# A change to a kernel

A Trainium2 kernel in raw Bass. Each change is traced through the code before it is run; then its result is given, and at the end why.

## The inputs

From the reference program:

~~~python
D_MODEL = 1024
BATCH = 1
SEQ = 256
DEPTH = 1
DEC_BATCH = 8
DEC_SEQ = 1
PAST_LEN = 1024
PAGE_SIZE = 128
GDN_HEADS = 8
GDN_DK = 64
GDN_DV = 64
GDN_CONV = 4
GDN_CHUNK = 64
GDN_QKV = 2 * GDN_HEADS * GDN_DK + GDN_HEADS * GDN_DV
DSA_HEADS = 8
DSA_KV_HEADS = 4
DSA_DH = 64
IDX_HEADS = 4
IDX_DIM = 64
TOPK_MAX = 256
Q_BLOCK = 128
MEM_LEN = 256
MEM_HEADS = 4
MEM_DH = 128
N_BRANCH = 3
BRANCH_W = 512
N_EXPERTS = 32
TOP_K = 4
D_FF = 1024
SWIGLU_LIMIT = 7.0
SWIGLU_ALPHA = 1.702
MOE_BLOCK = 128
EPS = 1e-6
SPLITS = (GDN_QKV, GDN_HEADS * GDN_DV, GDN_HEADS, GDN_HEADS,
          DSA_HEADS * DSA_DH, DSA_KV_HEADS * DSA_DH, DSA_KV_HEADS * DSA_DH,
          IDX_HEADS * IDX_DIM, IDX_DIM, IDX_HEADS,
          MEM_HEADS * MEM_DH, N_BRANCH * D_MODEL)
D_IN = sum(SPLITS)
kernel_name = "hybrid_gdn_dsa_mem_moe_step"
F32 = jnp.float32
gather_rows = jax.vmap(_rows)
~~~

The reference program's inputs, by name, type and shape:

~~~text
x_prompt: float32 [1, 256, 1024]
x_sample: float32 [8, 1, 1024]
cache_k: float32 [1, 80, 128, 4, 64]
cache_v: float32 [1, 80, 128, 4, 64]
cache_k_idx: float32 [1, 80, 128, 64]
cache_mem_k: float32 [1, 8, 256, 4, 128]
cache_mem_v: float32 [1, 8, 256, 4, 128]
state_gdn: float32 [1, 8, 8, 64, 64]
state_conv: float32 [1, 8, 3, 1536]
page_table: int32 [8, 8]
mem_prompt: float32 [1, 256, 1024]
norm_attn: float32 [1, 1024]
w_in: float32 [1, 1024, 6996]
conv_w: float32 [1, 4, 1536]
gdn_a_log: float32 [1, 8]
gdn_dt_bias: float32 [1, 8]
gdn_norm: float32 [1, 64]
norm_mem: float32 [1, 1024]
w_mem_kv: float32 [1, 1024, 1024]
w_branch: float32 [1, 3, 512, 1024]
w_out: float32 [1, 1024, 1024]
norm_ffn: float32 [1, 1024]
w_router: float32 [1, 1024, 32]
b_router: float32 [1, 32]
w_gate_up: float32 [1, 32, 1024, 2048]
b_gate_up: float32 [1, 32, 2048]
w_down: float32 [1, 32, 1024, 1024]
b_down: float32 [1, 32, 1024]
norm_final: float32 [1024]
~~~

## The kernel

This version passes the check below. Parts that the changes do not touch are left out, as marked.

~~~python
from contextlib import ExitStack
import concourse.bass as bass
from concourse import mybir
F32 = mybir.dt.float32
I32 = mybir.dt.int32
ALU = mybir.AluOpType
ACT = mybir.ActivationFunctionType
AX = mybir.AxisListType.X
P = 128
D = 1024
KD = D // P
NP, NS = 256, 8
NT = NP + NS
TOK = [(0, P), (P, P), (NP, NS)]
PAST, PAGE, NPAGES, NPOOL = 1024, 128, 8, 80
L = PAST + 1
NEG = -1e30
TAKEN = -3e38
# ... lines 19 to 26 stand in the diff
C_QKV, C_Z, C_B, C_A, C_DQ, C_DK, C_IQ, C_IK, C_IW, C_MQ, C_G = (
    0, 1536, 2048, 2056, 2064, 2576, 3088, 3344, 3408, 3412, 3924)
# ... lines 29 to 34 left out
RING_END = CHUNKS * 2048
PT0 = RING_END
HT0 = PT0 + NTILES * NT
# ... lines 38 to 43 stand in the diff
        ("sv_ps", 1), ("xT_ps", 8), ("memT_ps", 8), ("sidx_scores", 1), ("iw_ps", 1), ("sc8_ps", 1),
        ("iscore_ps", 2), ("mkT_ps", 4), ("tok_ps", 3), ("PTm_ps", 1), ("smv_step", 8),
        ("s64_ps", 1), ("PT64_ps", 1), ("sv_step", 8), ("cstate_ps", 1), ("crow_ps", 1),
# ... lines 47 to 53 stand in the diff
        ("smk_ready", 16), ("sm_exp", 1), ("sk_ready", 32), ("sa_exp", 1), ("csig_ready", 12),
        ("softplus_ready", 1), ("qksq_ready", 8), ("qkroot_ready", 8), ("eG_ready", 1),
        ("EG_ready", 4), ("gam_ready", 2), ("osq_ready", 4), ("oroot_ready", 4), ("root2_ready", 3),
        ("h2T_ready", 8), ("pexp_ready", 3), ("root3_ready", 3),
# ... lines 58 to 77 left out
def program(nc, x_prompt, x_sample, cache_k, cache_v, cache_k_idx, cache_mem_k, cache_mem_v,
# ... lines 79 to 84 left out
    with ctx:
        A = ctx.enter_context(nc.sbuf_tensor("arena", [P, ARENA], F32))
        def sb(name, cols, dt=F32):
            return ctx.enter_context(nc.sbuf_tensor(name, [P, cols], dt))
        sems = {}
        def S(name):
            if name in SHARED:
                name = SHARED[name][0]
            if name not in sems:
                sems[name] = ctx.enter_context(nc.semaphore(name))
            return sems[name]
        def after(name, count):
            return S(name), SHARED[name][1] + count
        def area(at, *shape):
            n = 1
            for s in shape:
                n *= s
            v = A[:, at:at + n]
            if len(shape) == 2:
                v = v.rearrange("p (a b) -> p a b", a=shape[0])
            if len(shape) == 3:
                v = v.rearrange("p (a b c) -> p a b c", a=shape[0], b=shape[1])
            return v
        bank = [ctx.enter_context(nc.psum_tensor(f"bank{i}", [P, 512], F32)) for i in range(8)]
        ident = sb("ident", P)
        blockones = sb("blockones", P)
        ones = sb("ones", P)
        before = sb("before", P)
# ... lines 113 to 115 left out
        strict = sb("strict", 64)
        level = sb("level", 6 * 64)
        headsel = sb("headsel", 512)
        seq64 = sb("seq64", 64)
# ... lines 120 to 126 stand in the diff
        svec = area(KT0, P)
        svT = sb("svT", 64)
        gnorm = sb("gnorm", 1)
        alog = sb("alog", 2)
# ... lines 131 to 185 left out
        X = area(Z0 + 7168, 2, 512)
# ... lines 187 to 206 left out
        acc = area(Z0 + 2112, 3, 1024)
        sgate = area(Z0 + 5184, 2, NT)
        gmul = area(Z0 + 5712, 2, NT)
# ... lines 210 to 237 stand in the diff
        npass = sb("npass", 4, I32)
        cntf = sb("cntf", 8)
        ring = area(0, CHUNKS, 2048)
        block = ctx.enter_context(nc.Block())
        def w_cols(w, c0, n):
            return w.rearrange("(k p) n -> p k n", p=P)[:, :, c0:c0 + n]
        pieces = [("idx", w_cols(w_in[0], C_IQ, 324), 324), ("dkv", w_cols(w_in[0], C_DK, 512), 512),
                  ("dq", w_cols(w_in[0], C_DQ, 512), 512), ("mq", w_cols(w_in[0], C_MQ, 512), 512),
                  ("mkw", w_cols(w_mem_kv[0], 0, 512), 512), ("mvw", w_cols(w_mem_kv[0], 512, 512), 512),
# ... lines 247 to 254 stand in the diff
            i = index[name]
            w = pieces[i][2]
# ... lines 257 to 259 left out
        def wait_piece(eng, name):
            i = index[name]
            eng.wait_ge(S(f"slot{i % RING_SLOTS}_loaded"), 16 * (i // RING_SLOTS + 1))
# ... lines 263 to 274 left out
        def wait_unit(eng, n):
            per = 16 * NPAGES
            got = sum(32 if units[m][0][0] == "m" else per for m in range(n % 3, n + 1, 3))
            eng.wait_ge(S(f"kv{n % 3}_loaded"), got)
# ... lines 279 to 298 left out
        def _(sp):
            sp.dma_start(xraw[:, 0:2, :], x_prompt[0].rearrange("(a p) d -> p a d", p=P)).then_inc(S("x_loaded"), 16)
            sp.dma_start(xraw[0:NS, 2, :], x_sample.rearrange("b o d -> (b o) d")).then_inc(S("x_loaded"), 16)
            sp.dma_start(memraw, mem_prompt[0].rearrange("(a p) d -> p a d", p=P)).then_inc(S("x_loaded"), 16)
            for i, (name, src, w) in enumerate(pieces):
                if i >= RING_SLOTS:
                    old = pieces[i - RING_SLOTS][0]
                    if old in n_proj:
                        sp.wait_ge(S("proj_done"), n_proj[old])
                    else:
                        sp.wait_ge(S("br_ps"), 8 * int(old[-2 if old[0] == "g" else -1]) + (4 if old[0] == "g" and old[-1] == "0" else 8))
                done = S(f"slot{i % RING_SLOTS}_loaded")
                if name[0:2] == "br":
                    src = w_branch[0, int(name[2])]
                    if name != "br1":
                        sp.dma_start(piece_view(name), src.rearrange("(c p) n -> p c n", p=P)).then_inc(done, 16)
                    else:
                        rows = src.rearrange("(t u j d) n -> u d t j n", t=2, u=2, j=2)
                        for u in range(2):
                            for t in range(2):
                                ins = sp.dma_start(piece_view(name)[u * 64:u * 64 + 64, 2 * t:2 * t + 2, :], rows[u][:, t])
# ... lines 320 to 343 stand in the diff
            sp.wait_ge(S("out_written"), 32)
        @block.gpsimd
        def _(pool):
            n = [0]
            def link(ins):
                n[0] += 1
                ins.then_inc(S("pool_done"), 1)
                pool.wait_ge(S("pool_done"), n[0])
# ... lines 352 to 367 left out
            pool.sem_inc(S("ident_ready"), 1)
# ... lines 369 to 405 left out
            pool.sem_inc(S("consts_ready"), 1)
# ... lines 407 to 434 left out
            pool.wait_ge(*after("sv_step", NS))
# ... lines 436 to 453 left out
            pool.dma_start(acc[:, 0:2, :], x_prompt[0].rearrange("(a p) d -> p a d", p=P)).then_inc(S("xagain_loaded"), 16)
            pool.dma_start(acc[0:NS, 2, :], x_sample.rearrange("b o d -> (b o) d")).then_inc(S("xagain_loaded"), 16)
            pool.dma_start(gffn, norm_ffn[0].partition_broadcast(P)).then_inc(S("moe_small"), 16)
# ... lines 457 to 464 stand in the diff
        def _(act):
            n = [0]
            def link(ins):
                n[0] += 1
                ins.then_inc(S("act_done"), 1)
                act.wait_ge(S("act_done"), n[0])
            def signal(ins, name):
                ins.then_inc(S(name), 1)
# ... lines 473 to 479 left out
            act.sem_inc(S("root_ready"), 1)
# ... lines 481 to 516 left out
            for dst_p, dst_s, t in ((k_prompt, k_sample, ktok), (v_prompt, v_sample, vtok)):
                act.dma_start(dst_p[0, 0].rearrange("(a p) h d -> p a (h d)", p=P), t[:, 0:2, :]).then_inc(S("act_stored"), 16)
                act.dma_start(dst_s[0].rearrange("b o h d -> (b o) (h d)"), t[0:NS, 2, :]).then_inc(S("act_stored"), 16)
            act.dma_start(kidx_prompt[0, 0].rearrange("(a p) d -> p a d", p=P), iktok[:, 0:2, :]).then_inc(S("act_stored"), 16)
            act.dma_start(kidx_sample[0].rearrange("b o d -> (b o) d"), iktok[0:NS, 2, :]).then_inc(S("act_stored"), 16)
# ... lines 522 to 590 left out
            for j, (c0, w) in enumerate(TOK):
                act.wait_ge(*after("x1_ready", 2 * (j + 1)))
                link(act.activation(sqs2[0:w, :], acc[0:w, j, :], ACT.Square, accum_out=ssq[0:w, j:j + 1]))
                signal(act.activation(rinv[0:w, j:j + 1], ssq[0:w, j:j + 1], ACT.Sqrt, bias=eps[0:w, :], scale=1.0 / D), "root2_ready")
            for k in range(KD):
                act.wait_ge(*after("h2T_ps", k + 1))
# ... lines 597 to 621 stand in the diff
                signal(act.activation(rinv[0:w, j:j + 1], ssq[0:w, j:j + 1], ACT.Sqrt, bias=eps[0:w, :], scale=1.0 / D), "root3_ready")
            act.wait_ge(S("act_stored"), 16 * 8)
        @block.tensor
        def _(pe):
            def mm(out, lhsT, rhs, start=True, stop=True, **kw):
                return pe.matmul(out, lhsT, rhs, start=start, stop=stop, **kw)
            def tr(out, in_, m):
                return pe.transpose(out, in_, ident[0:m, 0:m])
            pe.wait_ge(S("ident_ready"), 1)
            pe.wait_ge(S("small_loaded"), 112)
            tr(bank[7][:, 0:64], svec[0:64, :], 64).then_inc(S("sv_ps"), 1)
# ... lines 633 to 709 left out
            for a, (c0, w) in enumerate(TOK):
# ... lines 711 to 715 left out
                tr(bank[7][0:w, 0:64], proj[0:64, IK, c0:c0 + w], 64).then_inc(S("tok_ps"), 1)
# ... lines 717 to 781 left out
            def key_scores(m):
                b, t, hf = m // 4, (m // 2) % 2, m % 2
# ... lines 784 to 786 left out
                mm(bank[6 + hf][0:64, :], QdT[:, b * 2 + t, :], ktbuf[(16 + m) % 3], m < 2, False).then_inc(S("sk_used"), 1)
            for m in range(32):
                b, t, hf = m // 4, (m // 2) % 2, m % 2
# ... lines 790 to 823 left out
            tr(bank[1][0:8, 0:64], pnew[0:64, :], 64).then_inc(S("PT64_ps"), 1)
# ... lines 825 to 877 left out
            for a in range(2):
                for h in range(8):
                    r = slice((h % 2) * 64, (h % 2) * 64 + 64)
                    for nn in range(2):
                        cs = slice(a * P + nn * 64, a * P + nn * 64 + 64)
                        o = slice(nn * 64, nn * 64 + 64)
                        half = slice((h // 2) * 64, (h // 2) * 64 + 64)
# ... lines 885 to 986 left out
            for nb in range(3):
                wait_piece(pe, f"br{nb}")
                wb = piece_view(f"br{nb}")
                for d in range(KD):
                    hf = d // 4
                    if d % 4 == 0:
                        wait_piece(pe, f"g{nb}{hf}")
# ... lines 994 to 1006 left out
            for hf in range(2):
                wait_piece(pe, f"wo{hf}")
# ... lines 1009 to 1015 left out
            for k in range(KD):
                if k >= 4:
                    pe.wait_ge(*after("h2T_ready", k - 3))
                for j, (c0, w) in enumerate(TOK):
# ... lines 1020 to 1033 stand in the diff
            mm(bank[6][:, NE:2 * NE], ones[:, :], sel[:, 0, :], False, True)
            mm(bank[6][0:NS, 2 * NE:3 * NE], before[0:NS, 0:NS], sel[0:NS, 2, :], True, False)
            mm(bank[6][0:NS, 2 * NE:3 * NE], ones[:, 0:NS], sel[:, 0, :], False, False)
            mm(bank[6][0:NS, 2 * NE:3 * NE], ones[:, 0:NS], sel[:, 1, :], False, True)
            mm(bank[6][0:1, 3 * NE:4 * NE], ones[:, 0:1], sel[:, 0, :], True, False)
            mm(bank[6][0:1, 3 * NE:4 * NE], ones[:, 0:1], sel[:, 1, :], False, False)
# ... lines 1040 to 1046 stand in the diff
            for j, (c0, w) in enumerate(TOK):
                for hf in range(2):
                    if i >= 2:
                        pe.wait_ge(*after("bd_added", i - 1))
                    mm(bank[i % 2][0:w, :], probT[0:NE, c0:c0 + w], bdn[0:NE, hf * 512:(hf + 1) * 512]).then_inc(S("bd_ps"), 1)
                    i += 1
# ... lines 1053 to 1106 stand in the diff
            def link(ins):
                n[0] += 1
                ins.then_inc(S("ve_done"), 1)
                ve.wait_ge(S("ve_done"), n[0])
            def signal(ins, name):
                ins.then_inc(S(name), 1)
            def bc(ap, *shape):
                return ap.to_broadcast(list(shape))
# ... lines 1115 to 1125 left out
                signal(ve.tensor_scalar(hT[:, k, :], bank[k][:, 0:NT], svT[:, k:k + 1], None, ALU.mult), "hT_ready")
            for k in range(KD):
# ... lines 1128 to 1134 stand in the diff
            for l in range(6):
                link(ve.tensor_scalar(lv_i[:, :], xc_i[:, :], l, None, ALU.logical_shift_right))
                link(ve.tensor_scalar(level[:, l * 64:(l + 1) * 64], lv_i[:, :], 1, None, ALU.is_equal))
# ... lines 1138 to 1140 left out
            for i in range(4):
                s0 = (i % 2) * 64
                for h in range(2):
                    at = Z0 + 9216 + i
# ... lines 1145 to 1159 left out
            for a in range(2):
                ve.wait_ge(*after("iscore_ps", a + 1))
                for i in range(4):
# ... lines 1163 to 1167 left out
                    if i == 3:
                        ve.sem_inc(S("iscore_read"), 1)
# ... lines 1170 to 1183 left out
            def scale(i):
# ... lines 1185 to 1216 left out
            for h in range(4):
                at = Z0 + 4096 + h * 33
# ... lines 1219 to 1224 left out
            for t in range(2):
                for u in range(2):
                    for j in range(2):
                        at = Z0 + 3072 + t * 64 + 4 * t + 2 * u + j
# ... lines 1229 to 1268 left out
            ve.sem_inc(S("so_read"), 3)
# ... lines 1270 to 1277 left out
            ve.sem_inc(S("crow_ready"), 1)
# ... lines 1279 to 1329 left out
            for a in range(2):
                for w, cols in ((0, Gcols), (1, becols)):
# ... lines 1332 to 1335 left out
                    if w == 0:
# ... lines 1337 to 1339 left out
                        ve.sem_inc(S("row_read"), 1)
                        signal(ve.tensor_tensor(g3, g3, incl[:, :].unsqueeze(1).to_broadcast([P, 8, 64]), ALU.add), "gdiff_ready")
                    else:
# ... lines 1343 to 1345 left out
                        ve.sem_inc(S("row_read"), 1)
# ... lines 1347 to 1460 left out
            for hf in range(2):
                for j, (c0, w) in enumerate(TOK):
                    ve.wait_ge(S("x1_ps"), hf * 3 + j + 1)
                    link(ve.tensor_tensor(acc[0:w, j, hf * 512:(hf + 1) * 512], acc[0:w, j, hf * 512:(hf + 1) * 512],
                                          bank[hf * 3 + j][0:w, :], ALU.add))
            ve.sem_inc(S("x1_ready"), 6)
# ... lines 1467 to 1473 stand in the diff
                ve.wait_ge(*after("logit_ps", 3))
                lg = logit[0:w, j, :]
                link(ve.tensor_tensor(lg, bank[4][0:w, j * NE:(j + 1) * NE], brt[0:w, :], ALU.add))
# ... lines 1477 to 1482 left out
                link(ve.tensor_scalar(cntf[0:w, 5:6], cntf[0:w, 4:5], -1.0, float(TOPK), ALU.mult, ALU.add))
                link(ve.tensor_tensor_scan(cum, ones[0:w, 0:NE], eq, 0.0, ALU.mult, ALU.add))
                link(ve.tensor_scalar(cum, cum, cntf[0:w, 5:6], None, ALU.is_le))
                link(ve.tensor_tensor(eq, eq, cum, ALU.mult))
# ... lines 1487 to 1503 stand in the diff
            link(ve.reduce_sum(cntf[0:1, 6:7], cntf[0:1, 1:MAX_PASSES], AX))
            signal(ve.tensor_scalar(npass[0:1, 0:1], cntf[0:1, 6:7], 1.0, None, ALU.add), "passes_known")
            ve.wait_ge(*after("probT_ps", 1))
            signal(ve.tensor_copy(probT[0:NE, :], bank[7][0:NE, 0:NT]), "probT_ready")
            i = 0
            for j, (c0, w) in enumerate(TOK):
                for hf in range(2):
                    ve.wait_ge(*after("bd_ps", i + 1))
                    signal(ve.tensor_tensor(acc[0:w, j, hf * 512:(hf + 1) * 512], acc[0:w, j, hf * 512:(hf + 1) * 512],
                                            bank[i % 2][0:w, :], ALU.add), "bd_added")
                    i += 1
# ... lines 1515 to 1575 stand in the diff
                ve.wait_ge(*after("root3_ready", j + 1))
                link(ve.reciprocal(rinv[0:w, j:j + 1], rinv[0:w, j:j + 1]))
                signal(ve.scalar_tensor_tensor(out=acc[0:w, j, :], in0=acc[0:w, j, :], scalar=rinv[0:w, j:j + 1], in1=gfin[0:w, :],
# ... lines 1579 to 1602 left out
~~~

## The check

Each version is built for the chip and then run in the instruction-level simulator with its race detector on. The run must end, and the outputs must be finite and agree with the reference within bounds. A version can fail by a data race, a semaphore race, a deadlock, NaN or inf, wrong values, a read of memory that it has not written, or a refusal by the build. The simulator fills memory that was never written with NaN and refuses most reads of bytes that still belong to an earlier tile. The race detector takes semaphore waits and drains, with what follows from them, as order. Queue order serves between TensorE's matmuls and transposes, except in the row-tile case below; on another engine it does not order a compute instruction's write after an earlier compute instruction's read, whatever the distance. It also counts as data races, when nothing orders them, two engines on one PSUM bank and 32-partition quadrant, reads included; two matmuls from different row tiles of one tiling mode into one bank and quadrant; and two Pool instructions in which different Q7 cores both read or both write the same 16 partitions, the cores being counted from each operand's start partition. A wait on an engine's compute instruction covers its earlier compute instructions. Most reads of SBUF or PSUM bytes last written under another tensor's name are refused, padding included.

## Change 1, to the kernel above

~~~diff
--- before.py
+++ after.py
@@ -19,8 +19,9 @@
 EPS = 1e-6
 NE, TOPK, FF = 32, 4, 1024
 SLOTS = 64
-PAIRS = NE // 2
+HALF = FF // 2
 CHUNKS = 12
+DN = CHUNKS - KD
 LIMIT, ALPHA = 7.0, 1.702
 TOP_PROMPT, TOP_SAMPLE = 64, 256
 MAX_PASSES = -(-NT // SLOTS)
@@ -38,6 +39,8 @@
 OT0 = HT0 + KD * NT
 Z0 = OT0 + 12 * NT
 ARENA = Z0 + 12064
+PROB0 = Z0 + 7424
+SCOL0 = PROB0 + 3 * (NE + 1)
 assert KT0 + 1536 <= RING_END
 ORDERS = {
     "te_steps": [
@@ -47,7 +50,7 @@
         ("qksum_ps", 8), ("bg_ps", 1), ("G_ps", 1), ("GT_ps", 1), ("EG_ps", 4), ("BEs_ps", 1),
         ("row_ps", 4), ("kk_ps", 2), ("kvtok_ps", 2), ("ksr_ps", 1), ("uw_ps", 2), ("kS_ps", 1),
         ("vnr_ps", 1), ("outer_ps", 4), ("so_ps", 1), ("osum_ps", 4), ("h2T_ps", 8),
-        ("logit_ps", 3), ("bgu_ps", 1), ("rank_ps", 1), ("probT_ps", 1), ("bd_ps", 6),
+        ("logit_ps", 3), ("rank_ps", 1), ("probT_ps", 1), ("bd_ps", 6),
     ],
     "act_steps": [
         ("root_ready", 1), ("relu32_ready", 3), ("mkT_ready", 4), ("tok_ready", 3),
@@ -120,7 +123,7 @@
         seq64t = sb("seq64t", 8)
         head32 = sb("head32", 32)
         seq32t = sb("seq32t", 8)
-        iota_slot = sb("iota_slot", SLOTS)
+        iota_slot = sb("iota_slot", P)
         eps = sb("eps", 1)
         xc_i, ec_i, lv_i, slot_i = (area(KT0 + 128 + 64 * i, 64).bitcast(I32) for i in range(4))
         ptab = sb("ptab", 64, I32)
@@ -210,28 +213,27 @@
         M0 = PT0
         h2 = area(M0, 3, 1024)
         h2T = area(M0 + 3072, KD, NT)
-        xg = area(M0 + 5184, KD, 128)
-        actT = area(M0 + 6208, 8, 64)
-        gb = area(M0 + 6720, 8, 64)
-        sg = area(M0 + 7232, 8, 64)
-        ub = area(M0 + 7744, 8, 64)
-        yT = area(M0 + 8256, KD, 128)
-        yr = area(M0 + 9280, 1024)
-        Sg = area(M0 + 10304, 3, 2, 64)
-        Sw = area(M0 + 10688, 3, 2, 64)
-        SwT = area(M0 + 11072, NT)
+        xgT = area(M0 + 5184, 4, P)
+        xgs = area(M0 + 5696, HALF)
+        gate = area(M0 + 6208, HALF)
+        up = area(M0 + 6720, HALF)
+        sig = area(M0 + 7232, HALF)
+        actT = area(M0 + 7744, 4, P)
+        yx = area(M0 + 8256, HALF)
+        Sg = area(M0 + 8768, 3, SLOTS)
+        Sw = area(M0 + 8960, 3, P)
+        SwT = area(M0 + 9344, 3 * P)
+        brow = area(M0 + 9728, 2 * FF)
         gffn = area(Z0 + 10540, 1024)
         gfin = area(M0 + 12368, 1024)
         assert M0 + 13392 <= Z0, (M0 + 13392, Z0)
         bdn = area(Z0 + 6400, 1024)
-        bgr = area(Z0 + 7424, 4, 128)
-        bguT = area(Z0 + 7936, 512)
         wr = area(Z0 + 8448, KD, NE)
         brt = area(Z0 + 8704, NE)
         logit = area(Z0 + 8736, 3, NE)
-        prob = area(Z0 + 8832, 3, NE)
+        prob = area(PROB0, 3, NE + 1)
         sel = area(Z0 + 8928, 3, NE)
-        slotcol = area(Z0 + 9024, 3, NE)
+        slotcol = area(SCOL0, 3, NE + 1)
         probT = area(Z0 + 9120, NT)
         rt = area(Z0 + 9384, 4, NE)
         sqs2 = area(Z0 + 9512, 1024)
@@ -247,8 +249,8 @@
                   ("q", w_cols(w_in[0], 0, 512), 512), ("k", w_cols(w_in[0], 512, 512), 512),
                   ("v", w_cols(w_in[0], 1024, 512), 512), ("z", w_cols(w_in[0], C_Z, 528), 528)]
         for n in range(3):
-            gate = [(f"g{n}{hf}", w_cols(w_in[0], C_G + n * D + hf * 512, 512), 512) for hf in range(2)]
-            pieces += [gate[0], (f"br{n}", None, None), gate[1]]
+            gates = [(f"g{n}{hf}", w_cols(w_in[0], C_G + n * D + hf * 512, 512), 512) for hf in range(2)]
+            pieces += [gates[0], (f"br{n}", None, None), gates[1]]
         pieces += [("wo0", w_cols(w_out[0], 0, 512), 512), ("wo1", w_cols(w_out[0], 512, 512), 512)]
         index = {name: i for i, (name, _, _) in enumerate(pieces)}
         def piece_view(name):
@@ -320,24 +322,35 @@
                                 ins.then_inc(S("br1_part") if (u, t) != (1, 1) else done, 16)
                 else:
                     sp.dma_start(piece_view(name), src).then_inc(done, 16)
+            def load_gate_up(v, e):
+                for j in range(KD):
+                    sp.wait_ge(S("gu_free"), v * KD + (j + 1))
+                    sp.dma_start(ring[:, j, :], w_gate_up[0, bass.DynSlice(e, 1), j * P:(j + 1) * P, :]
+                                 .rearrange("o p n -> (o p) n")).then_inc(S(f"chunk{j}_loaded"), 16)
+                sp.wait_ge(S("bias_ps"), v + 1)
+                sp.dma_start(brow[0:1, :], b_gate_up[0, bass.DynSlice(e, 1)]).then_inc(S("brow_loaded"), 16)
+            def load_down(v, e):
+                for j in range(DN):
+                    sp.wait_ge(S("dn_free"), v * DN + (j + 1))
+                    r0 = j * 2 * P
+                    sp.dma_start(ring[:, KD + j, :].rearrange("p (c n) -> p c n", c=2),
+                                 w_down[0, bass.DynSlice(e, 1), r0:r0 + 2 * P, :]
+                                 .rearrange("o (c p) n -> p (o c) n", p=P)).then_inc(S(f"chunk{KD + j}_loaded"), 16)
             sp.wait_ge(S("x1_ps"), 6)
-            sp.sem_inc(S("ring_free"), CHUNKS)
+            sp.sem_inc(S("gu_free"), KD)
+            sp.sem_inc(S("dn_free"), DN)
+            sp.sem_inc(S("bias_ps"), 1)
             sp.wait_ge(*after("passes_known", 1))
             passes = sp.value_load(npass[0:1, 0:1], min_val=1, max_val=MAX_PASSES)
             with sp.Fori(0, passes) as q:
-                with sp.Fori(0, PAIRS) as p:
-                    for half in range(2):
-                        e = sp.snap(p * 2 + half)
-                        for j in range(CHUNKS):
-                            sp.wait_ge(S("ring_free"), (q * NE + p * 2 + half) * CHUNKS + j + 1)
-                            if j < KD:
-                                sp.dma_start(ring[:, j, :], w_gate_up[0, bass.DynSlice(e, 1), j * P:(j + 1) * P, :]
-                                             .rearrange("o p n -> (o p) n")).then_inc(S(f"chunk{j}_loaded"), 16)
-                            else:
-                                r0 = (j - KD) * 2 * P
-                                sp.dma_start(ring[:, j, :].rearrange("p (c n) -> p c n", c=2),
-                                             w_down[0, bass.DynSlice(e, 1), r0:r0 + 2 * P, :]
-                                             .rearrange("o (c p) n -> p (o c) n", p=P)).then_inc(S(f"chunk{j}_loaded"), 16)
+                v0 = sp.snap(q * NE)
+                load_gate_up(v0, 0)
+                with sp.Fori(0, NE - 1) as e:
+                    v = sp.snap(q * NE + e)
+                    e1 = sp.snap(e + 1)
+                    load_gate_up(v + 1, e1)
+                    load_down(v, e)
+                load_down(v0 + (NE - 1), NE - 1)
             sp.wait_ge(*after("y_ready", 3))
             sp.dma_start(y_prompt[0].rearrange("(a p) d -> p a d", p=P), acc[:, 0:2, :]).then_inc(S("out_written"), 16)
             sp.dma_start(y_sample.rearrange("b o d -> (b o) d"), acc[0:NS, 2, :]).then_inc(S("out_written"), 16)
@@ -457,8 +470,6 @@
             pool.dma_start(brt, b_router[0].partition_broadcast(P)).then_inc(S("moe_small"), 16)
             pool.dma_start(wr, w_router[0].rearrange("(k p) n -> p k n", p=P)).then_inc(S("moe_small"), 16)
             pool.dma_start(bdn[0:NE, :], b_down[0]).then_inc(S("moe_small"), 16)
-            pool.dma_start(bgr, b_gate_up[0].rearrange("e (m c) -> (e m) c", c=P).rearrange("(g r) c -> r g c", r=P))\
-                .then_inc(S("moe_small"), 16)
             pool.wait_ge(S("x1_ps"), 6)
             pool.dma_start(gfin, norm_final.partition_broadcast(P)).then_inc(S("gfin_loaded"), 16)
         @block.scalar
@@ -597,25 +608,41 @@
                 signal(act.activation(h2T[:, k, :], bank[k % 4][:, 0:NT], ACT.Copy), "h2T_ready")
             for j, (c0, w) in enumerate(TOK):
                 act.wait_ge(S("lmax_ready"), j + 1)
-                signal(act.activation(prob[0:w, j, :], logit[0:w, j, :], ACT.Exp, bias=cntf[0:w, j:j + 1]), "pexp_ready")
+                signal(act.activation(prob[0:w, j, 0:NE], logit[0:w, j, :], ACT.Exp, bias=cntf[0:w, j:j + 1]), "pexp_ready")
             act.wait_ge(*after("passes_known", 1))
             passes = act.value_load(npass[0:1, 0:1], min_val=1, max_val=MAX_PASSES)
+            act.sem_inc(S("xgT_ready"), 1)
+            def rows_out(g):
+                act.wait_ge(S("xg_ps"), g + 1)
+                act.activation(xgs, bank[0][:, :], ACT.Copy).then_inc(S("xgs_ready"), 1)
+            def columns_out(g):
+                act.wait_ge(S("xgT_ps"), g + 1)
+                act.activation(xgT, bank[1][:, :].rearrange("p (a b) -> p a b", a=4), ACT.Copy).then_inc(S("xgT_ready"), 1)
+            def sigmoid(v):
+                act.wait_ge(S("gate_clipped"), v + 1)
+                act.activation(sig, gate, ACT.Sigmoid, scale=ALPHA).then_inc(S("moe_sig"), 1)
+            def act_out(v):
+                act.wait_ge(S("actT_ps"), v + 1)
+                act.activation(actT, bank[5][:, :].rearrange("p (a b) -> p a b", a=4), ACT.Copy).then_inc(S("actT_ready"), 1)
+            def y_out(v):
+                act.wait_ge(S("y_ps"), v + 1)
+                act.activation(yx, bank[4][:, :], ACT.Copy).then_inc(S("yx_ready"), 1)
             with act.Fori(0, passes) as q:
-                with act.Fori(0, PAIRS) as p:
-                    it = q * PAIRS + p
-                    act.wait_ge(S("xg_ps"), it + 1)
-                    for j in range(2):
-                        act.activation(xg[:, 4 * j:4 * j + 4, :], bank[j][:, :].rearrange("p (a b) -> p a b", a=4), ACT.Copy)\
-                            .then_inc(S("xg_ready"), 1)
-                    for half in range(2):
-                        act.wait_ge(S("gate_clipped"), it * 2 + half + 1)
-                        act.activation(sg, gb, ACT.Sigmoid, scale=ALPHA).then_inc(S("moe_sig"), 1)
-                        act.wait_ge(S("ring_free"), (it * 2 + half + 2) * CHUNKS)
-                        act.activation(yT[:, :, half * 64:half * 64 + 64],
-                                       bank[4][:, :].rearrange("p (a b) -> p a b", a=8), ACT.Copy).then_inc(S("yT_ready"), 1)
-                    act.wait_ge(S("y_ps"), it + 1)
-                    for j in range(2):
-                        act.activation(yr[:, j * 512:(j + 1) * 512], bank[j][:, :], ACT.Copy).then_inc(S("yr_ready"), 1)
+                v0, g0 = act.snap(q * NE), act.snap(q * (NE + 1))
+                rows_out(g0)
+                columns_out(g0)
+                rows_out(g0 + 1)
+                sigmoid(v0)
+                columns_out(g0 + 1)
+                with act.Fori(0, NE - 1) as e:
+                    v, g = act.snap(q * NE + e), act.snap(q * (NE + 1) + e)
+                    act_out(v)
+                    rows_out(g + 2)
+                    sigmoid(v + 1)
+                    columns_out(g + 2)
+                    y_out(v)
+                act_out(v0 + (NE - 1))
+                y_out(v0 + (NE - 1))
             for j, (c0, w) in enumerate(TOK):
                 act.wait_ge(*after("acc_final", 1))
                 link(act.activation(sqs2[0:w, :], acc[0:w, j, :], ACT.Square, accum_out=ssq[0:w, j:j + 1]))
@@ -1020,14 +1047,11 @@
                     last = tr(bank[k % 4][:, c0:c0 + w], h2[0:w, j, k * P:(k + 1) * P], w)
                 last.then_inc(S("h2T_ps"), 1)
             pe.wait_ge(*after("h2T_ready", KD))
-            pe.wait_ge(S("moe_small"), 16 * 5)
+            pe.wait_ge(S("moe_small"), 16 * 4)
             for j, (c0, w) in enumerate(TOK):
                 for k in range(KD):
                     last = mm(bank[4][0:w, j * NE:(j + 1) * NE], h2T[:, k, c0:c0 + w], wr[:, k, :], k == 0, k == KD - 1)
                 last.then_inc(S("logit_ps"), 1)
-            for g in range(4):
-                last = tr(bank[5][:, g * P:(g + 1) * P], bgr[:, g, :], P)
-            last.then_inc(S("bgu_ps"), 1)
             pe.wait_ge(S("sel_ready"), 3)
             mm(bank[6][:, 0:NE], before[:, :], sel[:, 0, :])
             mm(bank[6][:, NE:2 * NE], before[:, :], sel[:, 1, :], True, False)
@@ -1040,7 +1064,7 @@
             mm(bank[6][0:1, 3 * NE:4 * NE], ones[0:NS, 0:1], sel[0:NS, 2, :], False, True).then_inc(S("rank_ps"), 1)
             pe.wait_ge(S("prob_ready"), 3)
             for j, (c0, w) in enumerate(TOK):
-                last = tr(bank[7][0:NE, c0:c0 + w], prob[0:w, j, :], w)
+                last = tr(bank[7][0:NE, c0:c0 + w], prob[0:w, j, 0:NE], w)
             last.then_inc(S("probT_ps"), 1)
             pe.wait_ge(*after("probT_ready", 1))
             i = 0
@@ -1053,54 +1077,92 @@
             pe.wait_ge(*after("bd_added", 6))
             pe.wait_ge(*after("passes_known", 1))
             passes = pe.value_load(npass[0:1, 0:1], min_val=1, max_val=MAX_PASSES)
+            pe.sem_inc(S("SwT_ps"), 1)
+            half_rows = (slice(0, SLOTS), slice(SLOTS, P))
+            def gather(g):
+                pe.wait_ge(S("Sg_ready"), g + 1)
+                for j, (c0, w) in enumerate(TOK):
+                    for hf in range(2):
+                        last = mm(bank[0][half_rows[hf], :], Sg[0:w, j, :], h2[0:w, j, hf * HALF:(hf + 1) * HALF], j == 0, j == 2)
+                last.then_inc(S("xg_ps"), 1)
+            def transpose_tokens(g):
+                pe.wait_ge(S("xgs_ready"), g + 1)
+                pe.wait_ge(S("xgT_ready"), g + 1)
+                for j in range(4):
+                    last = tr(bank[1][:, j * P:(j + 1) * P], xgs[:, j * P:(j + 1) * P], P)
+                last.then_inc(S("xgT_ps"), 1)
+            def gate_up(v, g, between):
+                pe.wait_ge(S("xgT_ready"), g + 2)
+                pe.wait_ge(S("brow_loaded"), (v + 1) * 16)
+                quarters = [(m // 2, m % 2, m * HALF) for m in range(4)]
+                for gu, hf, c0 in quarters:
+                    last = mm(bank[2 + gu][half_rows[hf], :], ones[0:1, 0:SLOTS], brow[0:1, c0:c0 + HALF], True, False)
+                last.then_inc(S("bias_ps"), 1)
+                for k in range(KD):
+                    pe.wait_ge(S(f"chunk{k}_loaded"), (v + 1) * 16)
+                    for gu, hf, c0 in quarters:
+                        last = mm(bank[2 + gu][half_rows[hf], :], xgT[:, k % 4, (k // 4) * SLOTS:(k // 4 + 1) * SLOTS],
+                                  ring[:, k, c0:c0 + HALF], False, k == KD - 1)
+                    last.then_inc(S("gu_free"), 1)
+                    if k in between:
+                        between[k]()
+            def transpose_act(v):
+                pe.wait_ge(S("act_ready"), v + 1)
+                pe.wait_ge(S("SwT_ready"), v + 1)
+                for j in range(4):
+                    last = tr(bank[5][:, j * P:(j + 1) * P], gate[:, j * P:(j + 1) * P], P)
+                last.then_inc(S("actT_ps"), 1)
+            def transpose_choice(v):
+                pe.wait_ge(S("Sw_ready"), v + 1)
+                pe.wait_ge(S("actT_ready"), v + 1)
+                for j, (c0, w) in enumerate(TOK):
+                    last = tr(bank[5][:, c0:c0 + w], Sw[0:w, j, :], w)
+                last.then_inc(S("SwT_ps"), 1)
+            def down(v):
+                pe.wait_ge(S("actT_ready"), v + 1)
+                pe.wait_ge(S("yx_ready"), v + 1)
+                for k in range(KD):
+                    if k % 2 == 0:
+                        pe.wait_ge(S(f"chunk{KD + k // 2}_loaded"), (v + 1) * 16)
+                    for hf in range(2):
+                        c0 = (k % 2) * D + hf * HALF
+                        last = mm(bank[4][half_rows[hf], :], actT[:, k % 4, (k // 4) * SLOTS:(k // 4 + 1) * SLOTS],
+                                  ring[:, KD + k // 2, c0:c0 + HALF], k == 0, k == KD - 1)
+                        if k == KD - 1 and hf == 1:
+                            last.then_inc(S("y_ps"), 1)
+                        elif k % 2 == 1 and hf == 1:
+                            last.then_inc(S("dn_free"), 1)
+                pe.sem_inc(S("dn_free"), 1)
+            def spread(v, j):
+                c0 = TOK[j][0]
+                if j == 0:
+                    pe.wait_ge(S("yx_ready"), v + 1)
+                    pe.wait_ge(S("SwT_ready"), v + 1)
+                pe.wait_ge(S("y_added"), v * 6 + (2 * j + 1))
+                for hf in range(2):
+                    mm(bank[6 + hf][:, :], SwT[half_rows[hf], c0:c0 + P], yx[half_rows[hf], :]).then_inc(S("add_ps"), 1)
             with pe.Fori(0, passes) as q:
-                with pe.Fori(0, PAIRS) as p:
-                    it = pe.snap(q * PAIRS + p)
-                    pe.wait_ge(S("slots_built"), it + 1)
-                    pe.wait_ge(S("yr_ready"), it * 2)
-                    for d in range(KD):
-                        for j, (c0, w) in enumerate(TOK):
-                            last = mm(bank[d // 4][:, (d % 4) * P:(d % 4 + 1) * P], h2[0:w, j, d * P:(d + 1) * P],
-                                      Sg[0:w, j, :, :].rearrange("p a b -> p (a b)"), j == 0, j == 2)
-                    last.then_inc(S("xg_ps"), 1)
-                    pe.wait_ge(S("SwT_ready"), it)
-                    for j, (c0, w) in enumerate(TOK):
-                        last = tr(bank[5][:, c0:c0 + w], Sw[0:w, j, :, :].rearrange("p a b -> p (a b)"), w)
-                    last.then_inc(S("SwT_ps"), 1)
-                    pe.wait_ge(S("xg_ready"), it * 2 + 2)
-                    for half in range(2):
-                        loaded = pe.snap((it * 2 + half + 1) * 16)
-                        pe.wait_ge(S("act_ready"), it * 2 + half)
-                        for k in range(KD):
-                            pe.wait_ge(S(f"chunk{k}_loaded"), loaded)
-                            for m in range(16):
-                                last = mm(bank[2 + m // 8][:, (m % 8) * 64:(m % 8) * 64 + 64],
-                                          ring[:, k, m * P:(m + 1) * P], xg[:, k, half * 64:half * 64 + 64],
-                                          k == 0 and m % 8 == 0, k == KD - 1, skip_group_check=True)
-                            last.then_inc(S("ring_free"), 1)
-                        pe.wait_ge(S("act_ready"), it * 2 + half + 1)
-                        pe.wait_ge(S("yT_ready"), it * 2 + half)
-                        for m in range(8):
-                            if m % 2 == 0:
-                                pe.wait_ge(S(f"chunk{KD + m // 2}_loaded"), loaded)
-                            for d in range(KD):
-                                last = mm(bank[4][:, d * 64:(d + 1) * 64],
-                                          ring[:, KD + m // 2, (m % 2) * D + d * P:(m % 2) * D + (d + 1) * P],
-                                          actT[:, m, :], m == 0 and d == 0, m == 7, skip_group_check=True)
-                            if m % 2 == 1:
-                                last.then_inc(S("ring_free"), 1)
-                    pe.wait_ge(S("yT_ready"), it * 2 + 2)
-                    for d in range(KD):
-                        last = tr(bank[d // 4][:, (d % 4) * P:(d % 4 + 1) * P], yT[:, d, :], P)
-                    last.then_inc(S("y_ps"), 1)
-                    pe.wait_ge(S("yr_ready"), it * 2 + 2)
-                    pe.wait_ge(S("SwT_ready"), it + 1)
-                    i = 0
-                    for j, (c0, w) in enumerate(TOK):
-                        for hf in range(2):
-                            pe.wait_ge(S("y_added"), it * 6 + max(i - 1, 0))
-                            mm(bank[6 + i % 2][0:w, :], SwT[:, c0:c0 + w], yr[:, hf * 512:(hf + 1) * 512]).then_inc(S("add_ps"), 1)
-                            i += 1
+                v0, g0 = pe.snap(q * NE), pe.snap(q * (NE + 1))
+                gather(g0)
+                transpose_tokens(g0)
+                gate_up(v0, g0, {6: lambda: gather(g0 + 1)})
+                transpose_tokens(g0 + 1)
+                with pe.Fori(0, NE - 1) as e:
+                    v, g = pe.snap(q * NE + e), pe.snap(q * (NE + 1) + e)
+                    transpose_act(v)
+                    gate_up(v + 1, g + 1, {0: lambda: spread(v, 0), 1: lambda: spread(v, 1), 2: lambda: spread(v, 2),
+                                           4: lambda: transpose_choice(v), 6: lambda: gather(g + 2)})
+                    transpose_tokens(g + 2)
+                    down(v)
+                last_v = v0 + (NE - 1)
+                transpose_act(last_v)
+                for j in range(3):
+                    spread(last_v, j)
+                transpose_choice(last_v)
+                down(last_v)
+            last_v = pe.snap(passes * NE)
+            for j in range(3):
+                spread(last_v, j)
         @block.vector
         def _(ve):
             n = [0]
@@ -1128,7 +1190,8 @@
                 ve.wait_ge(*after("memT_ps", k + 1))
                 signal(ve.tensor_scalar(memT[:, k, :], bank[k][:, 0:NP], svT[:, 8 + k:9 + k], None, ALU.mult), "memT_ready")
             ve.wait_ge(S("consts_ready"), 1)
-            link(ve.tensor_copy(iota_slot[:, :], slot_i[:, :]))
+            link(ve.tensor_copy(iota_slot[:, 0:SLOTS], slot_i[:, :]))
+            link(ve.tensor_copy(iota_slot[:, SLOTS:P], slot_i[:, :]))
             ve.wait_ge(S("consts_ready"), 1)
             link(ve.tensor_scalar(ec_i[:, :], ec_i[:, :], 63, None, ALU.bitwise_and))
             link(ve.tensor_tensor(xc_i[:, :], xc_i[:, :], ec_i[:, :], ALU.bitwise_xor))
@@ -1467,7 +1530,7 @@
             for j, (c0, w) in enumerate(TOK):
                 ve.wait_ge(*after("root2_ready", j + 1))
                 link(ve.reciprocal(rinv[0:w, j:j + 1], rinv[0:w, j:j + 1]))
-                ve.wait_ge(S("moe_small"), 16 * 5)
+                ve.wait_ge(S("moe_small"), 16 * 4)
                 signal(ve.scalar_tensor_tensor(out=h2[0:w, j, :], in0=acc[0:w, j, :], scalar=rinv[0:w, j:j + 1], in1=gffn[0:w, :],
                                                op0=ALU.mult, op1=ALU.mult), "h2_ready")
             for j, (c0, w) in enumerate(TOK):
@@ -1487,17 +1550,15 @@
                 signal(ve.tensor_tensor(sel[0:w, j, :], gt, eq, ALU.add), "sel_ready")
                 ve.wait_ge(S("sel_ready"), j + 1)
                 ve.wait_ge(*after("pexp_ready", j + 1))
-                link(ve.tensor_tensor(prob[0:w, j, :], prob[0:w, j, :], sel[0:w, j, :], ALU.mult))
-                link(ve.reduce_sum(cntf[0:w, 6:7], prob[0:w, j, :], AX))
+                link(ve.tensor_tensor(prob[0:w, j, 0:NE], prob[0:w, j, 0:NE], sel[0:w, j, :], ALU.mult))
+                link(ve.reduce_sum(cntf[0:w, 6:7], prob[0:w, j, 0:NE], AX))
                 link(ve.reciprocal(cntf[0:w, 7:8], cntf[0:w, 6:7]))
-                signal(ve.tensor_scalar(prob[0:w, j, :], prob[0:w, j, :], cntf[0:w, 7:8], None, ALU.mult), "prob_ready")
-            ve.wait_ge(*after("bgu_ps", 1))
-            link(ve.tensor_copy(bguT, bank[5][:, :]))
+                signal(ve.tensor_scalar(prob[0:w, j, 0:NE], prob[0:w, j, 0:NE], cntf[0:w, 7:8], None, ALU.mult), "prob_ready")
             ve.wait_ge(*after("rank_ps", 1))
             for j, (c0, w) in enumerate(TOK):
-                link(ve.tensor_scalar(slotcol[0:w, j, :], bank[6][0:w, j * NE:(j + 1) * NE], 1.0, None, ALU.add))
-                link(ve.tensor_tensor(slotcol[0:w, j, :], slotcol[0:w, j, :], sel[0:w, j, :], ALU.mult))
-                link(ve.tensor_scalar(slotcol[0:w, j, :], slotcol[0:w, j, :], -1.0, None, ALU.add))
+                link(ve.tensor_scalar(slotcol[0:w, j, 0:NE], bank[6][0:w, j * NE:(j + 1) * NE], 1.0, None, ALU.add))
+                link(ve.tensor_tensor(slotcol[0:w, j, 0:NE], slotcol[0:w, j, 0:NE], sel[0:w, j, :], ALU.mult))
+                link(ve.tensor_scalar(slotcol[0:w, j, 0:NE], slotcol[0:w, j, 0:NE], -1.0, None, ALU.add))
             link(ve.reduce_max(cntf[0:1, 0:1], bank[6][0:1, 3 * NE:4 * NE], AX))
             for m in range(1, MAX_PASSES):
                 link(ve.tensor_scalar(cntf[0:1, m:m + 1], cntf[0:1, 0:1], float(m * SLOTS), None, ALU.is_gt))
@@ -1515,61 +1576,84 @@
             ve.wait_ge(*after("bd_added", 6))
             ve.wait_ge(*after("passes_known", 1))
             passes = ve.value_load(npass[0:1, 0:1], min_val=1, max_val=MAX_PASSES)
+            link(ve.memset(prob[:, :, NE:NE + 1], 0.0))
+            link(ve.memset(slotcol[:, :, NE:NE + 1], -1.0))
+            link(ve.memset(yx, 0.0))
+            ve.memset(SwT, 0.0).then_inc(S("SwT_ready"), 1)
+            ve.sem_inc(S("yx_ready"), 1)
+            ve.sem_inc(S("y_added"), 1)
+            tiles_of = ((slice(0, 2), P), (slice(2, 3), NS))
+            def column(at, j, w, e):
+                nj = j.stop - j.start
+                return A[0:w, bass.DynSlice(e + (at + j.start * (NE + 1)), nj, NE + 1 if nj > 1 else 1)]
+            def choice(e):
+                for j, w in tiles_of:
+                    nj = j.stop - j.start
+                    ve.tensor_tensor(Sg[0:w, j, :], iota_slot[0:w, 0:SLOTS].unsqueeze(1).to_broadcast([w, nj, SLOTS]),
+                                     bc(column(SCOL0, j, w, e).unsqueeze(2), w, nj, SLOTS), ALU.is_equal).then_inc(S("Sg_step"), 1)
+            def choice_ready(g):
+                ve.wait_ge(S("Sg_step"), g * 2 + 2)
+                ve.sem_inc(S("Sg_ready"), 1)
+            def weighted_choice(v, e):
+                ve.wait_ge(S("SwT_ps"), v + 1)
+                for j, w in tiles_of:
+                    nj = j.stop - j.start
+                    ve.tensor_tensor(Sw[0:w, j, :], iota_slot[0:w, :].unsqueeze(1).to_broadcast([w, nj, P]),
+                                     bc(column(SCOL0, j, w, e).unsqueeze(2), w, nj, P), ALU.is_equal).then_inc(S("Sw_step"), 1)
+                ve.wait_ge(S("Sw_step"), v * 4 + 2)
+                for j, w in tiles_of:
+                    nj = j.stop - j.start
+                    ve.tensor_tensor(Sw[0:w, j, :], Sw[0:w, j, :], bc(column(PROB0, j, w, e).unsqueeze(2), w, nj, P), ALU.mult)\
+                        .then_inc(S("Sw_step"), 1)
+                ve.wait_ge(S("Sw_step"), v * 4 + 4)
+                ve.sem_inc(S("Sw_ready"), 1)
+            def SwT_out(v):
+                ve.wait_ge(S("SwT_ps"), v + 2)
+                ve.tensor_copy(SwT[:, 0:NT], bank[5][:, 0:NT]).then_inc(S("SwT_ready"), 1)
+            def activation(v):
+                ve.wait_ge(S("gu_free"), v * KD + 2 * KD)
+                ve.tensor_scalar(gate, bank[2][:, :], LIMIT, None, ALU.min).then_inc(S("gate_clipped"), 1)
+                ve.tensor_scalar(up, bank[3][:, :], LIMIT, -LIMIT, ALU.min, ALU.max).then_inc(S("up_clipped"), 1)
+                ve.wait_ge(S("up_clipped"), v + 1)
+                ve.wait_ge(S("moe_sig"), v + 1)
+                ve.scalar_tensor_tensor(out=gate, in0=up, scalar=1.0, in1=gate, op0=ALU.add, op1=ALU.mult)\
+                    .then_inc(S("gated"), 1)
+                ve.wait_ge(S("gated"), v + 1)
+                ve.tensor_tensor(gate, gate, sig, ALU.mult).then_inc(S("act_ready"), 1)
+            def add_outputs(v):
+                for j, (c0, w) in enumerate(TOK):
+                    for hf in range(2):
+                        at = acc[0:w, j, hf * HALF:(hf + 1) * HALF]
+                        ve.wait_ge(S("add_ps"), v * 6 + (2 * j + hf + 1))
+                        ve.tensor_tensor(at, at, bank[6 + hf][0:w, :], ALU.add).then_inc(S("y_added"), 1)
             with ve.Fori(0, passes) as q:
-                with ve.Fori(0, PAIRS) as p:
-                    it = ve.snap(q * PAIRS + p)
-                    ve.wait_ge(S("SwT_ps"), it)
-                    for j, w in ((slice(0, 2), P), (slice(2, 3), NS)):
-                        nj = j.stop - j.start
-                        for ee in range(2):
-                            at = Z0 + 9024 + j.start * NE
-                            sc = A[0:w, bass.DynSlice(p * 2 + (at + ee), 1 if nj == 1 else nj, 1 if nj == 1 else NE)]
-                            ve.tensor_tensor(Sg[0:w, j, ee, :], iota_slot[0:w, :].unsqueeze(1).to_broadcast([w, nj, 64]),
-                                             bc(sc.unsqueeze(2), w, nj, 64), ALU.is_equal).then_inc(S("Sg_step"), 1)
-                    ve.wait_ge(S("Sg_step"), it * 4 + 4)
-                    for j, w in ((slice(0, 2), P), (slice(2, 3), NS)):
-                        nj = j.stop - j.start
-                        for ee in range(2):
-                            at = Z0 + 8832 + j.start * NE
-                            pr = A[0:w, bass.DynSlice(p * 2 + (at + ee), 1 if nj == 1 else nj, 1 if nj == 1 else NE)]
-                            ve.tensor_tensor(Sw[0:w, j, ee, :], Sg[0:w, j, ee, :], bc(pr.unsqueeze(2), w, nj, 64), ALU.mult)\
-                                .then_inc(S("Sw_step"), 1)
-                    ve.wait_ge(S("Sw_step"), it * 4 + 4)
-                    ve.sem_inc(S("slots_built"), 1)
-                    ve.wait_ge(S("SwT_ps"), it + 1)
-                    ve.wait_ge(S("add_ps"), it * 6)
-                    ve.tensor_copy(SwT, bank[5][:, 0:NT]).then_inc(S("SwT_ready"), 1)
-                    for half in range(2):
-                        eb = p * 32 + (Z0 + 7936 + 16 * half)
-                        g_b = A[:, bass.DynSlice(eb, 8)]
-                        u_b = A[:, bass.DynSlice(eb + 8, 8)]
-                        ve.wait_ge(S("ring_free"), (it * 2 + half + 1) * CHUNKS + KD)
-                        ve.tensor_tensor(gb, bank[2][:, :].rearrange("p (a b) -> p a b", a=8), bc(g_b.unsqueeze(2), P, 8, 64),
-                                         ALU.add).then_inc(S("gb_step"), 1)
-                        ve.wait_ge(S("gb_step"), (it * 2 + half) * 2 + 1)
-                        ve.tensor_scalar(gb, gb, LIMIT, None, ALU.min).then_inc(S("gate_clipped"), 1)
-                        ve.tensor_tensor(ub, bank[3][:, :].rearrange("p (a b) -> p a b", a=8), bc(u_b.unsqueeze(2), P, 8, 64),
-                                         ALU.add).then_inc(S("ub_step"), 1)
-                        ve.wait_ge(S("ub_step"), (it * 2 + half) * 2 + 1)
-                        ve.tensor_scalar(ub, ub, LIMIT, -LIMIT, ALU.min, ALU.max).then_inc(S("ub_step"), 1)
-                        ve.wait_ge(S("ub_step"), (it * 2 + half) * 2 + 2)
-                        ve.wait_ge(S("moe_sig"), it * 2 + half + 1)
-                        ve.scalar_tensor_tensor(out=gb, in0=ub, scalar=1.0, in1=gb, op0=ALU.add, op1=ALU.mult)\
-                            .then_inc(S("gb_step"), 1)
-                        ve.wait_ge(S("gb_step"), (it * 2 + half) * 2 + 2)
-                        ve.tensor_tensor(actT, gb, sg, ALU.mult).then_inc(S("act_ready"), 1)
-                        ve.wait_ge(S("act_ready"), it * 2 + half + 1)
-                    i = 0
-                    for j, (c0, w) in enumerate(TOK):
-                        for hf in range(2):
-                            ve.wait_ge(S("add_ps"), it * 6 + i + 1)
-                            ve.tensor_tensor(acc[0:w, j, hf * 512:(hf + 1) * 512], acc[0:w, j, hf * 512:(hf + 1) * 512],
-                                             bank[6 + i % 2][0:w, :], ALU.add).then_inc(S("y_added"), 1)
-                            i += 1
-                    ve.wait_ge(S("y_added"), it * 6 + 6)
+                v0, g0 = ve.snap(q * NE), ve.snap(q * (NE + 1))
+                choice(0)
+                choice_ready(g0)
+                ve.wait_ge(S("xg_ps"), g0 + 1)
+                choice(1)
+                choice_ready(g0 + 1)
+                activation(v0)
+                with ve.Fori(0, NE - 1) as e:
+                    v, g = ve.snap(q * NE + e), ve.snap(q * (NE + 1) + e)
+                    add_outputs(v)
+                    weighted_choice(v, e)
+                    ve.wait_ge(S("xg_ps"), g + 2)
+                    choice(e + 2)
+                    choice_ready(g + 2)
+                    SwT_out(v)
+                    activation(v + 1)
+                last_v = v0 + (NE - 1)
+                add_outputs(last_v)
+                weighted_choice(last_v, NE - 1)
+                SwT_out(last_v)
+                ve.wait_ge(S("SwT_ready"), last_v + 2)
                 ve.tensor_scalar(slotcol[:, 0:2, :], slotcol[:, 0:2, :], -float(SLOTS), None, ALU.add).then_inc(S("next_pass"), 1)
                 ve.tensor_scalar(slotcol[0:NS, 2, :], slotcol[0:NS, 2, :], -float(SLOTS), None, ALU.add).then_inc(S("next_pass"), 1)
                 ve.wait_ge(S("next_pass"), q * 2 + 2)
+            last_v = ve.snap(passes * NE)
+            add_outputs(last_v)
+            ve.wait_ge(S("y_added"), last_v * 6 + 7)
             ve.sem_inc(S("acc_final"), 1)
             ve.wait_ge(S("gfin_loaded"), 16)
             for j, (c0, w) in enumerate(TOK):
~~~

### Trace

1. Hunks in diff order.
 - Constants: `HALF=512`, `DN=4`; `PROB0`, `SCOL0` place prob and slotcol at row pitch NE+1. `bgu_ps` leaves the te_steps order.
 - `iota_slot` widens to 128 columns.
 - Arena views: xgT, xgs, gate, up, sig, actT, yx, Sg, Sw, SwT, brow; bgr and bguT go.
 - SP: `gu_free`, `dn_free`, `bias_ps`, `brow_loaded`; loads run one expert ahead.
 - Pool: one small DMA fewer.
 - ACT: rows_out, columns_out, sigmoid, act_out, y_out (banks 0, 1, 5, 4).
 - PE: gather, transposes, gate_up (banks 2, 3), down (4), spread (6, 7), transpose_choice (5).
 - VE: choice, weighted_choice, SwT_out, activation, add_outputs.

2. Arena. From M0: xgT 5184, xgs 5696, gate 6208, up 6720, sig 7232, actT 7744, yx 8256, Sg 8768, Sw 8960, SwT 9344, brow 9728 to 11776, below gfin at 12368. None overlap. prob takes Z0+7424..7523 and slotcol 7523..7622, below wr at 8448. X covers Z0+7168..8192. Could ACT's Exp land on live X? It waits for `lmax_ready`, which follows logit_ps from PE, which waited for h2T. The earlier phase is behind that chain.

3. Counts of small loads: gffn, brt, wr, bdn make four, and both waits say `16 * 4`. Closed.

4. Pad column. `choice(e + 2)` at e=30 reads column 32. `memset(slotcol[:, :, NE:NE+1], -1.0)` is linked before it. The value is -1, then -65 after a pass, so it matches no slot and the 33rd gather gives finite zeros. For two rows DynSlice steps 33; for the sample row it has one element. Legal.

5. Gather and token transpose. Expert 0: Sg_step 2, Sg_ready 1, xg_ps 1, xgs_ready 1. `xgT_ready` starts at 1, so transpose_tokens(0) passes. columns_out(0) makes it 2, which gate_up(0,0) needs. At e=0, gather(2) needs Sg_ready 3, from choice(2) after xg_ps 2. At e=30, gather(32) is the 33rd, matching `q * (NE + 1)`. For the next pass, could choice(0) overwrite Sg too early? SwT_out(31) waited for SwT_ps 33, from PE after gather(32). Closed.

6. Layout. xgs row hf*64+s holds features hf*512 onward. Its transpose gives xgT[p, j, hf*64+s], and `xgT[:, k % 4, (k // 4) * SLOTS...]` is feature k*128+p. actT has the same layout. Quarters m*512 put gate in bank 2 and up in bank 3. w_down chunk k//2, half k%2, holds rows k*128+p. Values agree.

7. PSUM groups. Each start=True clears its bank in the quadrants it writes; the Trainium skill (PSUM) makes that region bank by quadrant. Half rows 0:64 and 64:128 use separate quadrants, so the two groups do not clear one another. Bias matmuls open all four groups before k=0. Spread uses K=64 at row 0 into bank 6 and at row 64 into bank 7, so different row tiles never meet in one bank.

8. Spread lags one expert. At v=0, `yx` and `SwT` are zeros by memset, with yx_ready 1, SwT_ready 1, y_added 1. At v=5 spread needs yx_ready 6 (y_out(4)) and SwT_ready 6 (SwT_out(4)). y_added waits of 31, 33, 35 free banks 6 and 7 pairwise. The last is spread(passes*32); VE waits for `last_v * 6 + 7`, which is 1 + 6*(passes*32+1). For j=2, SwT columns 264..383 stay zero and are defined. The acc read after an earlier add is ordered through spread's y_added wait and add_ps.

9. Bank 5. transpose_act(v) needs SwT_ready v+1 (prior VE read); transpose_choice(v) needs actT_ready v+1; SwT_out waits for SwT_ps v+2. SwT is overwritten only after PE passed spread(v). Bank 4: down(v) waits for yx_ready v+1. yx is overwritten after y_ps, later than spread(v).

10. Activation. VE waits for gu_free 8v+16, which is gate_up(v) complete. gate, up and sig are free because PE took act_ready for v-1 before gate_up(v). The same-engine reads wait for up_clipped, moe_sig and gated. Closed.

11. Gate-up ring. Chunk j of v needs gu_free 8v+j+1. The initial 8 plus matmul-attached increments make that gate_up(v-1) step j. brow waits for bias_ps v+1, attached to the fourth bias matmul. PE gate_up(v+1) precedes down(v), and SP uses the same order, so no cycle appears.

12. Down ring. `load_down` waits for `dn_free` at 4v+j+1, initially 4. In down(v-1), matmuls k=1, 3, 5 carry `then_inc(S("dn_free"), 1)`; k=7 carries only y_ps. The fourth increment is a bare `pe.sem_inc(S("dn_free"), 1)`. What orders it after the k=6, 7 reads of ring chunk 11? Nothing: no wait for y_ps stands before it. The Trainium skill on PSUM says an increment on a sequencer instruction may fire once earlier instructions are dispatched, with a matmul still in flight.

13. Numbers for v=1. After down(0) is queued, dn_free can be 5 from the bare increment alone. SP's wait for 5 then passes before k=1 completes, and the DMA into `ring[:, 8, :]` writes what k=0, 1 read. With all counts in place but k=7 unfinished, the wait for 8 lets the DMA into chunk 11 start under k=7.

14. Does another SP wait cover this? Before load_down(1), SP waits for gu_free and bias_ps of gate_up(1). PE issues gate_up(1) before down(0), so those counts say nothing about down(0). brow_loaded and the chunk semaphores are not waited on by SP. No cover. The rule that a wait on an engine's instruction covers earlier ones would help only if the bare increment counted as an engine instruction in the queue. By contrast, `choice_ready` and `weighted_choice` wait for their step counts before `sem_inc`.

15. Other bare increments: `SwT_ps` follows the bd_added wait; `yx_ready` follows a linked memset; `xgT_ready` guards nothing outstanding. These are harmless.

16. Ranking. Layout, counts and reuse close. The one open access is the down-weight DMA against down's matmul reads of chunks 8 to 11. The same increment also blurs which increment meets each dn_free wait, so a semaphore-race report is the nearby alternative. Forecast: a data race on the ring, with a pass possible if the bare increment is taken as ordered behind the matmuls.

Verdict before the run: it fails with a data race (chance of passing: 42 in 100).

### Result

The version failed with a semaphore race.

~~~text
SemaphoreRace: PE (I-6315) increments semaphore 110:dn_free from 7 to 8 and is not ordered after SP (I-8382)'s wait for it >= 5, which can be met by PE (I-6299) (incremented it to 5) and also by this update: on hardware the wait may pass after either.
~~~

## Trying a fix

Step 12 found it: the bare `pe.sem_inc(S("dn_free"), 1)` in `down(0)` is I-6315, taking `dn_free` from 7 to 8. I-6299 is the k=1 matmul that makes 5; SP's I-8382 is `load_down(1)` at j=0, whose wait for 5 either can meet.

~~~diff
--- before.py
+++ after.py
@@ -626,5 +626,5 @@
                 act.activation(actT, bank[5][:, :].rearrange("p (a b) -> p a b", a=4), ACT.Copy).then_inc(S("actT_ready"), 1)
             def y_out(v):
-                act.wait_ge(S("y_ps"), v + 1)
+                act.wait_ge(S("dn_free"), (v + 2) * DN)
                 act.activation(yx, bank[4][:, :], ACT.Copy).then_inc(S("yx_ready"), 1)
             with act.Fori(0, passes) as q:
@@ -1129,9 +1129,6 @@
                         last = mm(bank[4][half_rows[hf], :], actT[:, k % 4, (k // 4) * SLOTS:(k // 4 + 1) * SLOTS],
                                   ring[:, KD + k // 2, c0:c0 + HALF], k == 0, k == KD - 1)
-                        if k == KD - 1 and hf == 1:
-                            last.then_inc(S("y_ps"), 1)
-                        elif k % 2 == 1 and hf == 1:
+                        if k % 2 == 1 and hf == 1:
                             last.then_inc(S("dn_free"), 1)
-                pe.sem_inc(S("dn_free"), 1)
             def spread(v, j):
                 c0 = TOK[j][0]
~~~

All four `dn_free` increments now sit on matmuls, in order, so 5 comes only from k=1 and chunk 11 is freed by k=7. `y_out` waits for 4v+8: the initial 4 plus 4 for each of v+1 experts. The next increment follows those counted, and SP's initial 4 precedes the chunk loads that PE awaits. The main risk is a second fault that the first stop hid, such as a bound or wrong values; the other handshakes recount cleanly. Chance of passing: 84 in 100.

The patched version passed the check.

The run confirms that the race on `dn_free` is gone and that no second fault showed in the simulator; the patched version was not run on a chip. The patch cures the fault. It adds no wait: `y_out` now waits on `dn_free`, whose count 4v+8 comes from the same last matmul that carried `y_ps`. Nothing of the change is given up except the separate `y_ps` count. Its two hunks were tested only together.

## Why change 1 failed

The deciding rule is on the Trainium skill's PSUM page: sequencer instructions such as semaphore operations wait only for dispatch of earlier instructions, so such an increment, with no wait for those instructions and no drain before it, is no completion signal. Before the change, every `ring_free` increment of PE sat on a matmul, the last down matmul included, and ACT waited on that same count. A chip could be harmed too (not run): the DMA into a ring chunk may start while a matmul still reads it.

The trace in hindsight. Steps 12 to 14 reached the cause; step 16 misnamed the report. Step 13 had already written that "dn_free can be 5 from the bare increment alone", which is a wait that different increments can meet. Step 16 still put the ring data race first and called the semaphore race "the nearby alternative". It gave no reason why the memory overlap would be reported ahead of the ambiguous count.

Step 16 also kept a pass open "if the bare increment is taken as ordered behind the matmuls", although step 12 had cited the rule against that.

Step 2's ranges hold when read with the end left out: 3 × 33 is 99 columns, so prob ends before Z0+7523 and slotcol before Z0+7622. The bare increments of step 15 are unchanged in the patched version and drew no report there.

To carry over. When a change replaces a completion increment on the last matmul with a bare `sem_inc`, check that the engine first waits for its matmuls or executes an explicit drain. If it does neither, the count is no proof that the matmuls have finished. If the same semaphore also counts matmul increments, an earlier wait on it can be met by either; that is a semaphore race unless something orders the bare increment after that wait or after the increments that the wait counts.
